# A change to a kernel

A Trainium2 kernel in Tile for eight cores. Each change is traced through the code before it is run; then its result is given, and at the end why.

## The inputs

From the reference program:

~~~python
D_MODEL = 2048
BATCH = 1
SEQ = 256
DEPTH = 2
Q_BLOCK = 128
ROPE_THETA = 500000.0
ROPE_FRACTION_DENOM = 4
NORM_EPS = 1e-6
A_HEADS = 4
A_QK_DIM = 64
A_V_DIM = 128
B_HEADS = 4
B_HEAD_DIM = 128
IDX_HEADS = 8
IDX_DIM = 64
IDX_TOPK_MAX = 256
C_HEADS = 8
C_NOPE_DIM = 128
C_ROPE_DIM = 64
C_QK_DIM = C_NOPE_DIM + C_ROPE_DIM
C_V_DIM = 128
C_KV_RANK = 512
N_BRANCHES = 3
A_OUT = A_HEADS * A_V_DIM
B_OUT = B_HEADS * B_HEAD_DIM
C_OUT = C_HEADS * C_V_DIM
MIX_WIDTH = A_OUT + B_OUT + C_OUT
IN_WIDTHS = (
    A_HEADS * 2 * A_QK_DIM,
    A_HEADS * 2 * A_QK_DIM,
    A_OUT,
    B_HEADS * B_HEAD_DIM,
    B_HEAD_DIM,
    B_HEAD_DIM,
    IDX_HEADS * IDX_DIM,
    IDX_DIM,
    IDX_HEADS,
    C_HEADS * C_QK_DIM,
    C_KV_RANK,
    C_ROPE_DIM,
    N_BRANCHES * D_MODEL,
)
IN_WIDTH = sum(IN_WIDTHS)
D_FF = ((8 * D_MODEL + 3 * 256 - 1) // (3 * 256)) * 256
kernel_name = 'hybrid_gated_diff_dsa_mla_block'
_drawn_inputs = setup_float32
def setup_float32(seed: int = 0) -> dict:
    key = jax.random.key(0)
    ks = jax.random.split(key, 20)
    def nrm(k, shape, scale):
        return jax.random.normal(k, shape, jnp.float32) * scale
    def gain(k, n):
        return 1.0 + 0.02 * jax.random.normal(k, (DEPTH, n), jnp.float32)
    return {
        'x': nrm(ks[0], (BATCH, SEQ, D_MODEL), 1.0),
        'attn_norm': gain(ks[1], D_MODEL),
        'w_in': nrm(ks[2], (DEPTH, D_MODEL, IN_WIDTH), D_MODEL ** -0.5),
        'a_q_norm': gain(ks[3], A_QK_DIM),
        'a_k_norm': gain(ks[4], A_QK_DIM),
        'a_lambda': nrm(ks[5], (DEPTH, 4, A_QK_DIM), 0.1),
        'a_sub_norm': gain(ks[6], A_V_DIM),
        'b_q_norm': gain(ks[7], B_HEAD_DIM),
        'b_k_norm': gain(ks[8], B_HEAD_DIM),
        'idx_k_norm': gain(ks[9], IDX_DIM),
        'c_q_norm': gain(ks[10], C_QK_DIM),
        'c_kv_norm': gain(ks[11], C_KV_RANK),
        'w_kv_b': nrm(ks[12], (DEPTH, C_KV_RANK, C_HEADS * (C_NOPE_DIM + C_V_DIM)), C_KV_RANK ** -0.5),
        'c_k_norm': gain(ks[13], C_QK_DIM),
        'w_branch': nrm(ks[14], (DEPTH, MIX_WIDTH, D_MODEL), MIX_WIDTH ** -0.5),
        'w_out': nrm(ks[15], (DEPTH, D_MODEL, D_MODEL), D_MODEL ** -0.5),
        'ffn_norm': gain(ks[16], D_MODEL),
        'w_gate_up': nrm(ks[17], (DEPTH, D_MODEL, 2 * D_FF), D_MODEL ** -0.5),
        'w_down': nrm(ks[18], (DEPTH, D_FF, D_MODEL), D_FF ** -0.5),
    }
def setup_float32(seed=0):
    import zlib
    import numpy as np
    out = dict(_drawn_inputs(seed))
    spreads = {}
    factors = {'attn_norm': 3.419,
     'a_q_norm': 8.0,
     'a_k_norm': 8.0,
     'a_sub_norm': 7.711,
     'b_q_norm': 8.0,
     'b_k_norm': 8.0,
     'idx_k_norm': 6.831,
     'c_q_norm': 8.0,
     'c_kv_norm': 8.0,
     'c_k_norm': 8.0,
     'ffn_norm': 2.701}
    for name, (base, spread) in spreads.items():
        noise = np.random.default_rng([zlib.crc32(name.encode()), seed]).standard_normal(out[name].shape)
        drawn = base * np.exp(spread * noise) if base else spread * noise
        out[name] = __import__('jax').numpy.asarray(drawn.astype(out[name].dtype))
    for name, factor in factors.items():
        out[name] = (out[name] * factor).astype(out[name].dtype)
    return out
def setup_inputs():
    return {k: jnp.asarray(v).astype(jnp.bfloat16) for k, v in setup_float32(0).items()}
~~~

## The kernel

This version passes the check below. Parts that the changes do not touch are left out, as marked.

~~~python
import math
import ml_dtypes
import numpy as np
import concourse.bass as bass
from concourse import mybir
BF = mybir.dt.bfloat16
F32 = mybir.dt.float32
F16 = mybir.dt.float16
A = mybir.AluOpType
AF = mybir.ActivationFunctionType
AX = mybir.AxisListType
ALL = ("core_a", "core_b", "hbm")
GROUPS = [list(range(8))]
D = 2048
# ... lines 15 to 48 left out
def _tables():
# ... lines 50 to 61 left out
    c2, s2 = _cs(64, 16, pos)
# ... lines 63 to 75 left out
    idb = np.eye(128, dtype=np.float32)
# ... lines 77 to 96 left out
def kernel(tc, ins, outs):
    nc = tc.nc
    pid = nc.sync.partition_id()
# ... lines 100 to 103 left out
    d_f16 = nc.inline_tensor(f16t, name="t_f16")
# ... lines 105 to 108 left out
    dma = nc.sync.dma_start
    from contextlib import ExitStack
    with ExitStack() as es:
        cpool = es.enter_context(tc.sbuf_pool(name="const", bufs=1))
        wpool = es.enter_context(tc.sbuf_pool(name="wts", bufs=NW))
        rpool = es.enter_context(tc.sbuf_pool(name="recv", bufs=1))
        kx = es.enter_context(tc.sbuf_pool(name="wkx", bufs=2))
        phase = ExitStack()
        def open_phase(name):
            return phase.enter_context(tc.sbuf_pool(name=name, bufs=1, reuse_waits="tile"))
        k1 = open_phase("start")
        pp = es.enter_context(tc.psum_pool(name="pp", bufs=1))
        def ps(tag, dt=F32, cols=512):
            return pp.tile([128, cols], dt, name="ps" + tag, tag=tag, bufs={"mm": 2, "sm": 2}.get(tag, 1))
        def mmt():
            return ps("mm")
# ... lines 125 to 130 stand in the diff
        nbf = bft.shape[1]
        tbf = cpool.tile([128, nbf], BF, name="tbf")
# ... lines 133 to 140 stand in the diff
        nc.vector.memset(one1[:], 1.0)
        one32 = cpool.tile([128, 128], F32, name="one32")
        nc.vector.memset(one32[:], 1.0)
        gr = cpool.tile([64, 128], BF, name="gr")
# ... lines 145 to 152 left out
        def wdma(out, in_):
            d = nc.sync.dma_start(out=out, in_=in_)
            if len(hist) >= WFREE:
                tc.add_manual_dep(d.ins, hist[-WD], mybir.DependencyInfo(mybir.DependencyClass.Sync, mybir.DependencyReason.DATA), reason="weight load depth")
            hist.append(d.ins.name)
        def load_rest(l, part, t=None):
# ... lines 159 to 184 left out
        def load_gu(l):
            w = w_gu[l]
            gs, us = [], []
# ... lines 188 to 198 left out
        def load_dn(l):
            t = []
            for q in range(3):
                g = wtile()
                for s in range(2):
                    kb = q * 2 + s
# ... lines 205 to 208 left out
        def load_kvb(l):
            w = cpool.tile([128, 4, 256], BF, name="wkvb")
            wdma(out=w[:], in_=kv(w_kv[l]))
            return w
        W = {}
# ... lines 214 to 248 stand in the diff
        W["kvb", 0] = load_kvb(0)
        xsh = cpool.tile([128, 2, 256], BF, name="xsh")
# ... lines 251 to 257 stand in the diff
            return tcm[:, o:o + n]
        id32, ones = T("id32"), one32[:]
        id16 = tf16[:]
        W["gates", 0] = load_gates(0)
        W["br", 0] = load_cols(w_br[0], None)
        W["out", 0] = load_cols(w_o[0], None)
# ... lines 264 to 270 stand in the diff
        g_t = cpool.tile([128, 3, 2, 256], F16, name="g_t")
        hbuf = rpool.tile([128, 8, 2, 256], F16, name="hbuf")
        st8 = rpool.tile([8, 256], F32, name="st8")
        def tt(eng, o, a, b, op):
            eng.tensor_tensor(out=o, in0=a, in1=b, op=op)
        def rsq(dst, ss, n, rows_, lo=0):
            nc.scalar.activation(dst, ss, AF.Ln, scale=1.0 / n, bias=eps[lo:lo + rows_])
            nc.scalar.activation(dst, dst, AF.Exp, scale=-0.5)
        def xchg(stream, pairs, outs_):
            with tc.collective(replica_groups=GROUPS, shared_outs=outs_, sems=1, stream=stream) as cc:
                (recv,) = cc.sems
                inc = 0
                for dst, src, kw in pairs:
                    inc += cc.remote_dma_broadcast_einops(dst, src, remote_sem=recv, **kw)
                cc.wait_inc(recv, inc, acquire=outs_)
        H = [slice(0, 128), slice(128, 256)]
        hlo_t = rpool.tile([128, 8, 2, 256], F16, name="hlo", tag="rAC")
        h16 = hbuf[:].rearrange("p r j t -> p (r j) t")
        hl16 = hlo_t[:].rearrange("p r j t -> p (r j) t")
# ... lines 290 to 310 stand in the diff
        def late_params():
            gp = smt(BF)
            nc.tensor.transpose(gp[:, 0:64], gr[:], idb[0:64, 0:64])
            nc.vector.tensor_copy(gT[:], gp[:, 0:64])
        def late_params2():
            for j in range(2):
                tp = smt(BF)
                for b in range(2):
                    nc.tensor.transpose(tp[:, H[b]], xsh[:, b, j * 128:(j + 1) * 128], idb)
                nc.scalar.activation(xs[:, j, :], tp[:, 0:256], AF.Copy)
            for l in range(2):
                li = 0.8 - 0.6 * math.exp(-0.3 * l)
                pr = cpool.tile([128, 2, 64], F32, name="lampr")
                lv = load_la(l)[:].rearrange("p (a b d) -> p a b d", a=2, b=2)
                tt(nc.gpsimd, pr[:], lv[:, :, 0, :], lv[:, :, 1, :], A.mult)
                sm = cpool.tile([128, 2], F32, name="lamsm")
                nc.vector.tensor_reduce(out=sm[:], in_=pr[:], axis=AX.X, op=A.add)
                ex = cpool.tile([128, 2], F32, name="lamex")
                nc.scalar.activation(ex[:], sm[:], AF.Exp)
                nl = cpool.tile([128, 1], F32, name=f"nlam{l}")
                tt(nc.vector, nl[:], ex[:, 1:2], ex[:, 0:1], A.subtract)
                nc.vector.tensor_scalar(nl[:], nl[:], 1.0, -li, A.mult, A.add)
                gs_ = cpool.tile([128, 1], F32, name=f"gsub{l}")
                nc.vector.tensor_scalar(gs_[:], G("sub", l), 1.0 - li, 0.0, A.mult, A.add)
                nlam[2 * l], nlam[2 * l + 1] = nl, gs_
        def send_h(h, gname, gl):
            hs = kx.tile([128, 2, 128], F16, name="hs")
            sqx = kx.tile([128, 2, 128], BF, name="sqx")
            for j in range(2):
                nc.scalar.activation(hs[:, j, :], xs[:, j, H[h]], AF.Copy, scale=G(gname, gl, j))
            tt(nc.vector, sqx[:], xs[:, :, H[h]], xs[:, :, H[h]], A.mult)
            sp = smt()
            for j in range(2):
                nc.tensor.matmul(sp[0:1, 0:128], oneb[:, 0:1], sqx[:, j, :], start=(j == 0), stop=(j == 1))
            sps = kx.tile([1, 128], F32, name="sps")
# ... lines 346 to 351 stand in the diff
        class Attn:
            pass
        def wsl(t, a, b):
            return lambda kb: t[:, kb, a:b]
        def attn_proj(l):
            first = l == 0
# ... lines 358 to 376 stand in the diff
                n = t1 - t0
                if j == 0:
# ... lines 379 to 385 stand in the diff
                    nc.vector.tensor_scalar(z[:], z[:], -40.0, 0.0, A.max, A.add)
# ... lines 387 to 393 stand in the diff
            nm = k.tile([128, n], F32, name="nm" + nm_)
            su = k.tile([128, n], F32, name="su" + nm_)
            for i, (a, b) in enumerate(blocks):
                nc.vector.tensor_reduce(out=nm[:, i:i + 1], in_=s[:, a:b], axis=AX.X, op=A.max, negate=True)
            nc.vector.tensor_scalar(nm[:], nm[:], scale, 0.0, A.mult, A.add)
            for i, (a, b) in enumerate(blocks):
                nc.scalar.activation(p[:, a:b], s[:, a:b], AF.Exp, bias=nm[:, i:i + 1], scale=scale, accum_out=su[:, i:i + 1])
# ... lines 401 to 420 stand in the diff
            QT = F32 if first else F16
            SQ = F32 if first else BF
            ET = F32 if first else F16
            one_, blk_ = (ones, T("blk")) if first else (oneb, blkb)
            rA_, rB_, rK_, rQ_, id_ = (T("rotA"), T("rotB"), T("rotK"), T("rotQ"), id32) if first else (rotAb, rotBb, rotKb, rotQb, idb)
            wkvb = W["kvb", l]
            done = set()
            def rope_in(x_, g, cos, sin, us, uc):
                nc.vector.scalar_tensor_tensor(out=us, in0=x_, scalar=g, in1=sin, op0=A.mult, op1=A.mult)
                nc.vector.scalar_tensor_tensor(out=uc, in0=x_, scalar=g, in1=cos, op0=A.mult, op1=A.mult)
            def rope_mm(dst, rot, id_, us, uc):
                nc.tensor.matmul(dst, rot, us, start=True, stop=False)
                nc.tensor.matmul(dst, id_, uc, start=False, stop=True)
# ... lines 434 to 441 stand in the diff
                ys = tl("ys", ET)
                tt(nc.vector, ys[:], S.p0[:, 0:256], rstd[:], A.mult)
                xchg("e1", [(e1[:], ys[:], dict(repeat="R p t -> S p R t"))], [e1[:]])
            def send_q():
                yq = tl("yq", ET)
                tt(nc.vector, yq[:], S.p1[:, 0:256], rstd[:], A.mult)
                xchg("q", [(rq[:], yq[:], dict(rearrange="R p (S t) -> S p R t"))], [rq[:]])
            yA = tl("yA", QT)
            yC = k.tile([128, 2, 256], QT, name="yC", tag="yC")
            def evac_a():
# ... lines 452 to 458 stand in the diff
                for b in range(2):
                    nc.tensor.matmul(rp[:, b:b + 1], rstd[:, H[b]], id32[:, 0:1], start=True, stop=True)
# ... lines 461 to 467 stand in the diff
                for i, (q, kk) in enumerate(parts):
                    nc.tensor.matmul(s[:, 0:128], q[:, 0:128], kk[:, 0:128], start=(i == 0), stop=False)
                nc.tensor.matmul(s[:, 0:128], idb, mkb, start=False, stop=True)
# ... lines 471 to 487 left out
            def chain_A():
                sq, rn = tl("Asq", SQ, tag="A1"), tl("Arn", tag="A1")
                us, uc = tl("Aus", QT, tag="A2"), tl("Auc", QT, tag="A3")
                nc.scalar.activation(sq[:], yA[:], AF.Square)
                rope_in(yA[:], G("A", l), T("cA"), T("sA"), us[:], uc[:])
                ss = ps("P2")
                nc.tensor.matmul(ss[:, 256:512], blk_, sq[:], start=True, stop=True)
                rsq(rn[:], ss[:, 256:512], 64, 128)
                rp = smt()
                rope_mm(rp[:, 0:256], rA_, id_, us[:], uc[:])
                qA = k.tile([64, 256], QT, name="qA", tag="A2")
                kA = k.tile([64, 256], QT, name="kA", tag="A3")
                tt(nc.vector, qA[:], rp[0:64, 0:256], rn[0:64], A.mult)
                tt(nc.vector, kA[:], rp[64:128, 0:256], rn[64:128], A.mult)
# ... lines 502 to 528 stand in the diff
                for kb in range(4):
                    nc.scalar.activation(chi[:, kb, :], e1[:, kb, :], AF.Copy, scale=G("ckv", l, kb))
                if first:
# ... lines 532 to 545 stand in the diff
                nc.vector.tensor_copy(rkc[:], pk[:, 256:258])
                for i in range(n):
# ... lines 548 to 585 stand in the diff
                nc.scalar.activation(sq2[64:128], e1[64:128, 6, :], AF.Square)
                rope_in(e1[:, 6, :], G("K", l), T("cK"), T("sK"), us[:], uc[:])
                nc.scalar.activation(sq[:], e1[:, 4, :], AF.Square)
                pi = ps("P1")
                nc.tensor.matmul(pi[64:128, 256:512], one_[64:128, 64:128], sq2[64:128], start=True, stop=True)
                rope_mm(pi[:, 0:256], rK_, id_, us[:], uc[:])
                rn2, rn = tl("Irn", tag="I1"), tl("Brn", tag="B1")
                rsq(rn2[64:128], pi[64:128, 256:512], 64, 64, lo=64)
                kI = tl("kI", QT, tag="I2")
# ... lines 595 to 601 left out
                pi = ps("P1")
# ... lines 603 to 614 left out
                pt = ps("P1", F16)
# ... lines 616 to 619 left out
            def chain_Bq():
                sq = tl("Qsq", SQ, tag="Q1")
                us, uc = tl("Qus", QT, tag="Q2"), tl("Quc", QT)
# ... lines 623 to 629 left out
                pq = ps("P0")
# ... lines 631 to 636 left out
                nc.scalar.activation(qI[64:128], pq[64:128, 0:256], AF.Copy)
                sel = k.tile([128, 2, 32], F32, name="sel")
                tt(nc.vector, sel[:], pq[:, 384:448].rearrange("p (g t) -> p g t", g=2), T("dm").unsqueeze(1).to_broadcast([128, 2, 32]), A.mult)
                rnq = k.tile([64, 4, 32], F32, name="rnq")
# ... lines 641 to 648 stand in the diff
                for g in range(2):
                    nc.tensor.matmul(pr[:, g * 256:(g + 1) * 256], qI[64:128, g * 128:(g + 1) * 128], kIs[0][64:128], start=True, stop=True)
                nc.scalar.activation(rel[:].rearrange("p g k -> p (g k)"), pr[:], AF.Relu)
                yield
                sc = ps("P0")
                for g in range(2):
                    nc.tensor.matmul(sc[0:32, 0:256], sel[:, g, :], rel[:, g, :], start=(g == 0), stop=(g == 1))
                wrk = k.tile([32, 256], F32, name="wrk")
                tt(nc.vector, wrk[:], sc[0:32, 0:256], tper[0:32, 2, :], A.add)
                m8 = k.tile([32, 8], F32, name="m8", bufs=2)
# ... lines 659 to 672 stand in the diff
                nc.tensor.matmul(sB[:, 0:256], repb[0:32, :], mB[:], start=False, stop=True)
                p = tl("pB", F16)
                softmax(sB, [(0, 256)], p, 128 ** -0.5, k, "B")
                yield
                pt = ps("P0", F16)
                for b in range(2):
                    nc.tensor.transpose(pt[:, H[b]], p[:, H[b]], id16)
                pts = tl("ptsB", F16)
                nc.scalar.activation(pts[:], pt[:, 0:256], AF.Copy)
                yield
# ... lines 683 to 753 stand in the diff
            F = Attn()
            acts = [kf.tile([128, 6, 128], F16, name=f"act{h}") for h in range(2)]
            rd = rpool.tile([128, 2, 8, 256], F16, name="rd", tag="e1")
# ... lines 757 to 780 left out
            def down(h):
                part = kf.tile([128, 2048], F16, name="part", bufs=2)
# ... lines 783 to 800 left out
            def reduce(h):
                pr = smt()
                for R in range(8):
                    nc.tensor.matmul(pr[:, 0:256], id16, rd[:, h, R, :], start=(R == 0), stop=(R == 7 and l == 0))
# ... lines 805 to 810 stand in the diff
                    fo = kx.tile([128, 256], BF, name="fo")
                    nc.vector.tensor_copy(fo[:], pr[:, 0:256])
                    xchg(f"o{h}", [(fin[:, h], fo[:], dict(repeat="R p c -> S p R c"))], [fin[:, h]])
                    nc.sync.dma_start(out=out[0, H[h], :].rearrange("p (r c) -> p r c", r=8), in_=fin[:, h])
            F.reduce = reduce
# ... lines 816 to 842 stand in the diff
        F = ffn(0, kf)
        W["rest", 1] = load_rest(1, 0)
        load_rest(1, 1, W["rest", 1])
# ... lines 846 to 859 left out
        S = attn_proj(1)
# ... lines 861 to 868 left out
        phase.close()
        S.k = open_phase("attn1")
# ... lines 871 to 891 stand in the diff
        fin = rpool.tile([128, 2, 8, 256], BF, name="fin", tag="rAC")
        F = ffn(1, kf)
# ... lines 894 to 901 left out
~~~

## The check

Each version is built for the chip and then run in the instruction-level simulator with its race detector on. The run must end, and the outputs must be finite and agree with the reference within bounds. A version can fail by a data race, a semaphore race, a deadlock, NaN or inf, wrong values, a read of memory that it has not written, or a refusal by the build. The simulator fills memory that was never written with NaN and refuses most reads of bytes that still belong to an earlier tile. Tile gives a tile its slot at its first write; tiles of one tag take their slots in the order in which the code first writes them, while other ready work may be reordered; a deadlock over slots is found when the kernel is built.

## Change 1, to the kernel above

~~~diff
--- before.py
+++ after.py
@@ -125,6 +125,8 @@
         def smt(dt=F32):
             return ps("sm", dt)
         nc.scalar.preload_act_table_set("natural_log_exp_and_others")
+        g0r = cpool.tile([16, 128], BF, name="g0r")
+        dma(out=g0r[:], in_=ins["attn_norm"][0].rearrange("(k p) -> k p", p=128))
         xn = [k1.tile([128, D], BF, name=f"xn{b}") for b in range(2)]
         for b in range(2):
             dma(out=xn[b][:], in_=x[0, b * 128:(b + 1) * 128, :])
@@ -133,8 +135,6 @@
         nc.gpsimd.dma_start(out=tbf[:], in_=d_bf[:, :])
         idb, mkb, repb, oneb, blkb, rotAb, rotBb = (tbf[:, i * 128:(i + 1) * 128] for i in range(7))
         rotKb, rotQb = tbf[:, 896:1024], tbf[:, 1024:1152]
-        g0r = cpool.tile([16, 128], BF, name="g0r")
-        nc.gpsimd.dma_start(out=g0r[:], in_=ins["attn_norm"][0].rearrange("(k p) -> k p", p=128))
         eps = cpool.tile([128, 1], F32, name="eps")
         nc.vector.memset(eps[:], 1e-6)
         one1 = cpool.tile([128, 1], F32, name="one1")
@@ -214,35 +214,37 @@
         W["rest", 0] = load_rest(0, 0)
         rows = {}
         r = 0
-        for l in range(2):
-            def put(name, n, src, c0=0, c1=128, eng=None):
-                nonlocal r
-                if n:
-                    rows[(name, l)] = r
-                    r += n
-                base = rows[(name, l)]
-                cnt = max(n, 1)
-                (eng or nc.gpsimd).dma_start(out=gr[base:base + cnt, c0:c1], in_=src)
-            put("A", 1, ins["a_q_norm"][l:l + 1, :], 0, 64)
-            put("A", 0, ins["a_k_norm"][l:l + 1, :], 64, 128)
-            put("bk", 1, ins["b_k_norm"][l:l + 1, :])
-            put("q0", 2, ins["b_q_norm"][l].rearrange("(s d) -> s d", s=2), 0, 64)
-            rows[("q1", l)] = rows[("q0", l)] + 1
-            put("K", 1, ins["c_k_norm"][l:l + 1, 0:64], 0, 64)
-            put("K", 0, ins["idx_k_norm"][l:l + 1, :], 64, 128)
-            put("cqr", 1, ins["c_q_norm"][l:l + 1, 0:64], 0, 64)
-            put("cqn", 1, ins["c_q_norm"][l:l + 1, 64:192])
-            put("ckn", 1, ins["c_k_norm"][l:l + 1, 64:192])
-            put("ckv", 4, ins["c_kv_norm"][l].rearrange("(k p) -> k p", p=128))
-            put("sub", 1, ins["a_sub_norm"][l:l + 1, :])
-        for l in range(2):
-            put("attn", 2, ins["attn_norm"][l].rearrange("(k p) -> k p", p=128)[bass.ds(pid * 2, 2), :], eng=nc.sync)
-            put("ffn", 2, ins["ffn_norm"][l].rearrange("(k p) -> k p", p=128)[bass.ds(pid * 2, 2), :], eng=nc.sync)
+        def put(name, n, src, c0=0, c1=128, eng=None):
+            nonlocal r
+            if n:
+                rows[name] = (r, n)
+                r += 2 * n
+            base, n = rows[name]
+            dst = gr[base:base + 2 * n, c0:c1]
+            (eng or nc.gpsimd).dma_start(out=dst, in_=src)
+        put("A", 1, ins["a_q_norm"][:, :], 0, 64)
+        put("A", 0, ins["a_k_norm"][:, :], 64, 128)
+        put("bk", 1, ins["b_k_norm"][:, :])
+        put("q", 2, ins["b_q_norm"].rearrange("l (s d) -> (l s) d", s=2), 0, 64)
+        put("K", 1, ins["c_k_norm"][:, 0:64], 0, 64)
+        put("K", 0, ins["idx_k_norm"][:, :], 64, 128)
+        put("ckv", 4, ins["c_kv_norm"].rearrange("l (k p) -> (l k) p", p=128))
+        put("cqr", 1, ins["c_q_norm"][:, 0:64], 0, 64)
+        put("cqn", 1, ins["c_q_norm"][:, 64:192])
+        put("ckn", 1, ins["c_k_norm"][:, 64:192])
+        put("sub", 1, ins["a_sub_norm"][:, :])
+        for nm_ in ("attn", "ffn"):
+            rows[nm_] = (r, 2)
+            r += 4
         assert r <= 64
         tcm = cpool.tile([128, common.shape[1]], F32, name="tcm")
         dma(out=tcm[:], in_=d_common[:, :])
         tf16 = cpool.tile([128, 128], F16, name="tf16")
-        nc.gpsimd.dma_start(out=tf16[:], in_=d_f16[:, :])
+        dma(out=tf16[:], in_=d_f16[:, :])
+        for nm_ in ("attn", "ffn"):
+            b_ = rows[nm_][0]
+            for l in range(2):
+                dma(out=gr[b_ + 2 * l:b_ + 2 * l + 2, :], in_=ins[nm_ + "_norm"][l].rearrange("(k p) -> k p", p=128)[bass.ds(pid * 2, 2), :])
         tper = cpool.tile([128, 3, 256], F32, name="tper")
         dma(out=tper[:], in_=d_per[bass.ds(pid, 1)].rearrange("a p k f -> (a p) k f"))
         load_rest(0, 1, W["rest", 0])
@@ -251,7 +253,7 @@
         dma(out=xsh[:], in_=x[0].rearrange("(b p) f -> p b f", p=128)[:, :, bass.ds(pid * 256, 256)])
         def load_la(l):
             la = cpool.tile([128, 256], BF, name=f"la{l}")
-            nc.gpsimd.dma_start(out=la[:], in_=ins["a_lambda"][l:l + 1].rearrange("a i d -> a (i d)").to_broadcast([128, 256]))
+            dma(out=la[:], in_=ins["a_lambda"][l:l + 1].rearrange("a i d -> a (i d)").to_broadcast([128, 256]))
             return la
         def T(k):
             o, n = off[k]
@@ -264,7 +266,7 @@
         gT = cpool.tile([128, 64], F32, name="gT")
         g0T = cpool.tile([128, 16], F32, name="g0T")
         def G(name, l, i=0, rows_=128, lo=0):
-            c = rows[(name, l)] + i
+            c = rows[name][0] + l * rows[name][1] + i
             return gT[lo:lo + rows_, c:c + 1]
         xs = cpool.tile([128, 2, 256], F32, name="xs")
         rstd = cpool.tile([128, 256], F32, name="rstd")
@@ -290,21 +292,26 @@
         gps = smt(BF)
         nc.tensor.transpose(gps[:, 0:16], g0r[:], idb[0:16, 0:16])
         nc.vector.tensor_copy(g0T[:], gps[:, 0:16])
-        ssn = k1.tile([128, 2], F32, name="ssn")
+        ssn = k1.tile([128, 2, 2], F32, name="ssn")
+        def squares(b):
+            hw = D // 2
+            ja = k1.tile([128, hw], BF, name="ja")
+            jb = k1.tile([128, hw], BF, name="jb")
+            nc.scalar.activation(ja[:], xn[b][:, 0:hw], AF.Square, accum_out=ssn[:, b, 0:1])
+            nc.vector.scalar_tensor_tensor(out=jb[:], in0=xn[b][:, hw:D], scalar=1.0, in1=xn[b][:, hw:D], op0=A.mult, op1=A.mult, accum_out=ssn[:, b, 1:2])
+        squares(0)
         for kb in range(16):
-            tp = ps("sm" if kb % 2 else "mm", BF)
+            tp = ps(("mm", "sm", "P2", "mm", "sm", "P3")[kb % 6], BF)
             for b in range(2):
                 nc.tensor.transpose(tp[:, H[b]], xn[b][:, kb * 128:(kb + 1) * 128], idb)
             nc.scalar.activation(h16[:, kb, :], tp[:, 0:256], AF.Copy, scale=g0T[:, kb:kb + 1])
             nc.vector.scalar_tensor_tensor(out=hl16[:, kb, :], in0=tp[:, 0:256], scalar=g0T[:, kb:kb + 1], in1=h16[:, kb, :], op0=A.mult, op1=A.subtract)
-        junk = k1.tile([128, D], BF, name="junk")
-        nc.scalar.activation(junk[:], xn[0][:], AF.Square, accum_out=ssn[:, 0:1])
-        junk2 = k1.tile([128, D], BF, name="junk2")
-        nc.vector.scalar_tensor_tensor(out=junk2[:], in0=xn[1][:], scalar=1.0, in1=xn[1][:], op0=A.mult, op1=A.mult, accum_out=ssn[:, 1:2])
+        squares(1)
         ssp = smt()
         for b in range(2):
             dg = k1.tile([128, 128], F32, name="dg", bufs=2)
-            nc.vector.tensor_scalar(dg[:], idb, ssn[:, b:b + 1], 0.0, A.mult, A.add)
+            nc.vector.tensor_scalar(dg[:], ones, ssn[:, b, 0:1], ssn[:, b, 1:2], A.mult, A.add)
+            tt(nc.vector, dg[:], dg[:], idb, A.mult)
             nc.tensor.matmul(ssp[:, H[b]], one32[:], dg[:], start=True, stop=True)
         rsq(rstd[:], ssp[:, 0:256], D, 128)
         nlam = [None] * 4
@@ -346,6 +353,7 @@
             nc.vector.tensor_copy(sps[:], sp[0:1, 0:128])
             xchg(f"h{h}", [(hbuf[:, :, :, H[h]], hs[:], dict(repeat="R p j t -> S p R j t")),
                        (st8[:, H[h]], sps[:], dict(repeat="R p t -> S (R p) t"))], [hbuf[:, :, :, H[h]], st8[:, H[h]]])
+        def recv_h(h):
             sg = smt()
             nc.tensor.matmul(sg[:, 0:128], ones[0:8, :], st8[:, H[h]], start=True, stop=True)
             rsq(rstd[:, H[h]], sg[:, 0:128], D, 128)
@@ -358,19 +366,22 @@
             wr, wg = W["rest", l], W["gates", l]
             S = Attn()
             S.p0, S.p1, S.p2, S.p3 = ps("P0"), ps("P1"), ps("P2"), ps("P3")
-            def mm(dst, wf, a, b, hl):
+            S.pcr = mmt()[0:64, 0:256] if first else S.p0[0:64, 256:512]
+            def mm(dst, wf, a, b, hl, part=None):
                 n = 32 if (hl and first) else 16
                 for i in range(n):
+                    if part is not None and i // 16 != part:
+                        continue
                     hh = h16 if i < 16 else hl16
                     nc.tensor.matmul(dst, wf(i % 16), hh[:, i % 16, a:b], start=(i == 0), stop=(i == n - 1))
             S.S = lambda a, b: mm(S.p0[:, a:b], wsl(wr[0], 0, 128), a, b, True)
             S.q = lambda a, b: mm(S.p1[:, a:b], wsl(wr[1], 0, 128), a, b, True)
             S.a = lambda a, b: mm(S.p2[:, a:b], wsl(wr[0], 128, 256), a, b, True)
-            S.cn = lambda a, b: mm(S.p3[:, a:b], wsl(wr[2], 64, 192), a, b, True)
-            S.cr = lambda a, b: mm(S.p0[0:64, 256 + a:256 + b], wsl(wr[2], 0, 64), a, b, True)
+            S.cn = lambda a, b, part=None: mm(S.p3[:, a:b], wsl(wr[2], 64, 192), a, b, True, part)
+            S.cr = lambda a, b, part=None: mm(S.pcr[:, a:b], wsl(wr[2], 0, 64), a, b, True, part)
             def v(b):
                 for kb in range(16):
-                    nc.tensor.matmul(S.p1[:, 256 + b * 128:384 + b * 128], h16[:, kb, H[b]], wr[1][:, kb, 128:256], start=(kb == 0), stop=(kb == 15))
+                    nc.tensor.matmul(S.p3[:, 256 + b * 128:384 + b * 128], h16[:, kb, H[b]], wr[1][:, kb, 128:256], start=(kb == 0), stop=(kb == 15))
             S.v = v
             S.pg = {}
             def gate(b, j, t0, t1):
@@ -379,7 +390,9 @@
                     S.pg[b, t0] = mmt()
                 pg = S.pg[b, t0]
                 mm(pg[:, j * n:(j + 1) * n], wsl(wg[b], j * 128, (j + 1) * 128), t0, t1, False)
-                if j == 1:
+            def gate_out(b, t0, t1):
+                    n = t1 - t0
+                    pg = S.pg[b, t0]
                     z = S.k.tile([128, 2, n], F16, name=f"zg{n}", bufs=2)
                     e = S.k.tile([128, 2, n], F32, name=f"eg{n}", bufs=2)
                     tt(nc.vector, z[:], pg[:, 0:2 * n].rearrange("p (j t) -> p j t", j=2), rstd[:, t0:t1].unsqueeze(1).to_broadcast([128, 2, n]), A.mult)
@@ -387,7 +400,7 @@
                     nc.scalar.activation(e[:], z[:], AF.Exp, scale=-1.0)
                     nc.scalar.activation(e[:], e[:], AF.Ln, bias=one1[:])
                     nc.scalar.activation(g_t[:, b, :, t0:t1], e[:], AF.Exp, scale=-1.0)
-            S.gate = gate
+            S.gate, S.gate_out = gate, gate_out
             return S
         def softmax(s, blocks, p, scale, k, nm_):
             n = len(blocks)
@@ -401,20 +414,9 @@
             nc.vector.reciprocal(su[:], su[:])
             for i, (a, b) in enumerate(blocks):
                 nc.vector.tensor_scalar(p[:, a:b], p[:, a:b], su[:, i:i + 1], 0.0, A.mult, A.add)
-        def rr(chains, fillers, hot=()):
-            chains = list(chains)
-            while chains or fillers:
-                for c in list(chains):
-                    try:
-                        if hot and c in hot:
-                            with tc.high_priority():
-                                next(c)
-                        else:
-                            next(c)
-                    except StopIteration:
-                        chains.remove(c)
-                if fillers:
-                    fillers.pop(0)()
+        def adv(*chains):
+            for c in chains:
+                next(c, None)
         def attn(l, S, pre):
             first = l == 0
             k = S.k
@@ -434,8 +436,9 @@
             e1 = rpool.tile([128, 8, 256], ET, name="e1", tag="e1")
             rq = rpool.tile([128, 8, 32], ET, name="rq")
             rAC = rpool.tile([128, 2, 8, 256], F16, name="rAC", tag="rAC")
-            rA, rC = rAC[:, 0], rAC[:, 1]
-            rB = rpool.tile([128, 4, 256], F16, name="rB")
+            rAB, rC = rAC[:, 0], rAC[:, 1]
+            rA = rpool.tile([128, 8, 32], F16, name="rA")
+            oAB = k.tile([128, 8, 32], F16, name="oAB")
             def tl(name, dt=F32, cols=256, **kw):
                 return k.tile([128, cols], dt, name=name, **kw)
             def send_e1():
@@ -452,7 +455,7 @@
                 tt(nc.vector, yA[:], S.p2[:, 0:256], rstd[:], A.mult)
             def evac_c():
                 tt(nc.vector, yC[:, 0, :], S.p3[:, 0:256], rstd[:], A.mult)
-                tt(nc.vector, yC[0:64, 1, :], S.p0[0:64, 256:512], rstd[0:64], A.mult)
+                tt(nc.vector, yC[0:64, 1, :], S.pcr, rstd[0:64], A.mult)
             vA = k.tile([128, 2, 128], F16, name="vA")
             def evac_v():
                 rp = smt()
@@ -461,7 +464,7 @@
                 rcol = k.tile([128, 2], F32, name="rcol")
                 nc.vector.tensor_copy(rcol[:], rp[:, 0:2])
                 for b in range(2):
-                    nc.scalar.activation(vA[:, b, :], S.p1[:, 256 + b * 128:384 + b * 128], AF.Copy, scale=rcol[:, b:b + 1])
+                    nc.scalar.activation(vA[:, b, :], S.p3[:, 256 + b * 128:384 + b * 128], AF.Copy, scale=rcol[:, b:b + 1])
             def attention(parts, v, scale, dst, tag, nm_):
                 s = ps(tag)
                 np_ = len(parts)
@@ -502,27 +505,39 @@
                 yield
                 oA = tl("oA", F16)
                 yield from attention([(qA[:], kA[:])], vA[:], 64 ** -0.5, oA[:], "P2", "A")
-                xchg("a", [(rA, oA[:], dict(repeat="R p t -> S p R t"))], [rA])
-                done.add("A")
+                xchg("a", [(rA[:], oA[:], dict(rearrange="R p (S t) -> S p R t"))], [rA[:]])
+                yield
+                rAv = rA[:].rearrange("p (h s) t -> p h s t", s=2)
+                dd = k.tile([128, 4, 32], F32, name="dd")
+                nc.vector.scalar_tensor_tensor(out=dd[:], in0=rAv[:, :, 1, :], scalar=nlam[2 * l][:], in1=rAv[:, :, 0, :], op0=A.mult, op1=A.add)
+                sqd = k.tile([128, 128], F32, name="sqd")
+                nc.scalar.activation(sqd[:], dd[:].rearrange("p h t -> p (h t)"), AF.Square)
+                ss = ps("P2")
+                nc.tensor.matmul(ss[:, 0:128], ones, sqd[:], start=True, stop=True)
+                rnd = k.tile([128, 4, 32], F32, name="rnd")
+                rsq(rnd[:].rearrange("p h t -> p (h t)"), ss[:, 0:128], 128, 128)
+                nc.vector.scalar_tensor_tensor(out=oAB[:, 0:4, :], in0=dd[:], scalar=nlam[2 * l + 1][:], in1=rnd[:], op0=A.mult, op1=A.mult)
             krr = k.tile([64, 256], QT, name="krr")
             s2k = k.tile([64, 256], SQ, name="s2k")
-            def chain_C():
-                qCn, qCr = tl("qCn", QT), k.tile([64, 256], QT, name="qCr")
-                kCn, kCr = tl("kCn", QT), k.tile([64, 256], QT, name="kCr")
-                s1, s2 = tl("Csq", SQ, tag="C1"), tl("Csq2", SQ, tag="C2")
-                us, uc = tl("Cus", QT, tag="C3"), tl("Cuc", QT, tag="C4")
+            qCn, qCr = tl("qCn", QT), k.tile([64, 256], QT, name="qCr")
+            kCn, kCr = tl("kCn", QT), k.tile([64, 256], QT, name="kCr")
+            vC = k.tile([128, 2, 128], F16, name="vC")
+            def chain_Cq():
+                s1, s2 = tl("Csq", SQ, tag="Cs"), tl("Csq2", SQ, tag="Cs2")
+                us, uc = tl("Cus", QT, tag="Cu"), tl("Cuc", QT, tag="Cs2")
                 nc.scalar.activation(s1[:], yC[:, 0, :], AF.Square)
                 nc.scalar.activation(s2[0:64], yC[0:64, 1, :], AF.Square)
                 rope_in(yC[0:64, 1, :], G("cqr", l, 0, 64), T("cK")[0:64], T("sK")[0:64], us[0:64], uc[0:64])
                 pc = ps("P3")
                 nc.tensor.matmul(pc[:, 0:256], one_, s1[:], start=True, stop=False)
                 nc.tensor.matmul(pc[:, 0:256], one_[0:64, :], s2[0:64], start=False, stop=True)
-                rn = tl("Crn", tag="C5")
+                rn = tl("Crn", tag="Cs")
                 rsq(rn[:], pc[:, 0:256], 192, 128)
                 rope_mm(pc[0:64, 256:512], rK_[0:64, 0:64], id_[0:64, 0:64], us[0:64], uc[0:64])
                 nc.vector.scalar_tensor_tensor(out=qCn[:], in0=yC[:, 0, :], scalar=G("cqn", l), in1=rn[:], op0=A.mult, op1=A.mult)
                 tt(nc.vector, qCr[:], pc[0:64, 256:512], rn[0:64], A.mult)
                 yield
+            def chain_Ck():
                 sqk = k.tile([128, 4, 256], BF, name="sqk", tag="big2")
                 nc.scalar.activation(sqk[:], e1[:, 0:4, :], AF.Square)
                 chi = k.tile([128, 4, 256], F16, name="chi", tag="chi")
@@ -532,14 +547,14 @@
                     clo = k.tile([128, 4, 256], F16, name="clo", tag="big2")
                     for kb in range(4):
                         nc.vector.scalar_tensor_tensor(out=clo[:, kb, :], in0=e1[:, kb, :], scalar=G("ckv", l, kb), in1=chi[:, kb, :], op0=A.mult, op1=A.subtract)
-                ss = ps("P3")
+                ss = ps("P1")
                 for kb in range(4):
                     nc.tensor.matmul(ss[:, 0:256], oneb, sqk[:, kb, :], start=(kb == 0), stop=(kb == 3))
                 rkv = tl("Crkv", tag="C1")
                 rsq(rkv[:], ss[:, 0:256], 512, 128)
                 yield
                 n = 8 if first else 4
-                pk = ps("P3")
+                pk = ps("P1")
                 for b in range(2):
                     nc.tensor.matmul(pk[:, 256 + b:257 + b], rkv[:, H[b]], id32[:, 0:1], start=True, stop=True)
                 rkc = k.tile([128, 2], F32, name="rkc")
@@ -548,38 +563,38 @@
                     nc.tensor.matmul(pk[:, 0:256], wkvb[:, i % 4, 0:128], (chi if i < 4 else clo)[:, i % 4, :], start=(i == 0), stop=(i == n - 1))
                 kn = tl("kn", QT, tag="C2")
                 tt(nc.vector, kn[:], pk[:, 0:256], rkv[:], A.mult)
-                pv = ps("P3")
+                pv = ps("P1")
                 for b in range(2):
                     for kb in range(4):
                         nc.tensor.matmul(pv[:, H[b]], chi[:, kb, H[b]], wkvb[:, kb, 128:256], start=(kb == 0), stop=(kb == 3))
-                vC = k.tile([128, 2, 128], F16, name="vC")
                 for b in range(2):
                     nc.scalar.activation(vC[:, b, :], pv[:, H[b]], AF.Copy, scale=rkc[:, b:b + 1])
                 yield
                 s1 = tl("Csqk", SQ, tag="C3")
                 nc.scalar.activation(s1[:], kn[:], AF.Square)
-                ss = ps("P3")
+                ss = ps("P1")
                 nc.tensor.matmul(ss[:, 0:256], one_, s1[:], start=True, stop=False)
                 nc.tensor.matmul(ss[:, 0:256], one_[0:64, :], s2k[:], start=False, stop=True)
                 rn = tl("Crnk", tag="C5")
                 rsq(rn[:], ss[:, 0:256], 192, 128)
                 nc.vector.scalar_tensor_tensor(out=kCn[:], in0=kn[:], scalar=G("ckn", l), in1=rn[:], op0=A.mult, op1=A.mult)
                 tt(nc.vector, kCr[:], krr[:], rn[0:64], A.mult)
-                yield
+            def chain_C():
                 oC = tl("oC", F16)
                 yield from attention([(qCn[:], kCn[:]), (qCr[:], kCr[:])], vC[:], 192 ** -0.5, oC[:], "P3", "C")
                 xchg("c", [(rC, oC[:], dict(repeat="R p t -> S p R t"))], [rC])
-                done.add("C")
             kB = k.tile([64, 2, 256], QT, name="kB")
             kIs = []
             vB = k.tile([128, 2, 128], F16, name="vB")
             gq = k.tile([128, 2, 256], F32, name="gq")
-            nc.gpsimd.tensor_copy(gq[64:128], tper[64:128, 0:2, :])
-            for i in range(2):
-                for s_ in range(2):
-                    v_ = [t_[0:64, i, :].rearrange("p (h s t) -> p h s t", s=2, t=32)[:, :, s_, :] for t_ in (gq, tper)]
-                    nc.gpsimd.tensor_scalar(v_[0], v_[1], G(f"q{s_}", l, 0, 64), 0.0, A.mult, A.add)
+            def make_gq():
+                nc.gpsimd.tensor_copy(gq[64:128], tper[64:128, 0:2, :])
+                for i in range(2):
+                    for s_ in range(2):
+                        v_ = [t_[0:64, i, :].rearrange("p (h s t) -> p h s t", s=2, t=32)[:, :, s_, :] for t_ in (gq, tper)]
+                        nc.gpsimd.tensor_scalar(v_[0], v_[1], G("q", l, s_, 64), 0.0, A.mult, A.add)
             def chain_Bk():
+                make_gq()
                 sq, sq2 = tl("Bsq", SQ, tag="B1"), tl("Isq", SQ, tag="I1")
                 us, uc = tl("Ius", QT, tag="I2"), tl("Iuc", QT)
                 us2, uc2 = tl("Bus", QT), tl("Buc", QT)
@@ -641,8 +656,6 @@
                 rsq(rnq[:].rearrange("p h t -> p (h t)"), pq[0:64, 256:384], 128, 64)
                 qf = k.tile([64, 2, 4, 32], QT, name="qf")
                 tt(nc.vector, qf[:], pq[0:64, 0:256].rearrange("p (h s t) -> p s h t", s=2, t=32), rnq[:].unsqueeze(1).to_broadcast([64, 2, 4, 32]), A.mult)
-                while "kI" not in done:
-                    yield
                 yield
                 rel = k.tile([128, 2, 256], F32, name="rel", tag="rel")
                 pr = ps("P0")
@@ -659,14 +672,12 @@
                 for it in range(8):
                     nc.vector.max(out=m8[:], in_=wrk[:])
                     nc.vector.match_replace(out=wrk[:], in_to_replace=m8[:], in_values=wrk[:], imm_value=-3.0e38)
-                    if it % 2:
+                    if it % 2 and it < 7:
                         yield
                 nsel = k.tile([32, 256], F32, name="nsel", tag="Q2")
                 nc.vector.tensor_scalar(nsel[:], wrk[:], -2.0e38, NEG, A.is_gt, A.mult)
                 mB = k.tile([32, 256], BF, name="mB")
                 tt(nc.vector, mB[:], nsel[:], tper[0:32, 2, :], A.add)
-                while "Bk" not in done:
-                    yield
                 sB = ps("P0")
                 for s_ in range(2):
                     nc.tensor.matmul(sB[:, 0:256], qf[:, s_].rearrange("p h t -> p (h t)"), kB[:, s_, :], start=(s_ == 0), stop=False)
@@ -683,71 +694,44 @@
                 ob = ps("P0")
                 for b in range(2):
                     nc.tensor.matmul(ob[:, 0:128], vB[:, b, :], pts[:, H[b]], start=(b == 0), stop=(b == 1))
-                oB = k.tile([128, 4, 32], F16, name="oB")
-                nc.scalar.activation(oB[:].rearrange("p h t -> p (h t)"), ob[:, 0:128], AF.Copy)
-                xchg("b", [(rB[:], oB[:], dict(repeat="R p h t -> S p h (R t)"))], [rB[:]])
-            aN = k.tile([128, 4, 256], F16, name="aN")
-            macs = []
+                nc.scalar.activation(oAB[:, 4:8, :].rearrange("p h t -> p (h t)"), ob[:, 0:128], AF.Copy)
+                xchg("b", [(rAB, oAB[:], dict(repeat="R p h t -> S p h (R t)"))], [rAB])
             wbr = W["br", l]
-            def chain_M():
-                while not ("A" in done):
-                    yield
-                yield
-                yield
-                for h in range(2):
-                    rAv = rA.rearrange("p (h s) t -> p h s t", s=2)
-                    dd = k.tile([128, 4, 128], F32, name="dd", tag="yC")
-                    nc.vector.scalar_tensor_tensor(out=dd[:], in0=rAv[:, :, 1, H[h]], scalar=nlam[2 * l][:], in1=rAv[:, :, 0, H[h]], op0=A.mult, op1=A.add)
-                    sqd = k.tile([128, 4, 128], BF, name="sqd")
-                    nc.scalar.activation(sqd[:], dd[:], AF.Square)
-                    ss = smt()
-                    nc.tensor.matmul(ss[:], oneb, sqd[:].rearrange("p h t -> p (h t)"), start=True, stop=True)
-                    rnd = k.tile([128, 4, 128], F32, name="rnd", tag="big2")
-                    rsq(rnd[:].rearrange("p h t -> p (h t)"), ss[:], 128, 128)
-                    nc.vector.scalar_tensor_tensor(out=aN[:, :, H[h]], in0=dd[:], scalar=nlam[2 * l + 1][:], in1=rnd[:], op0=A.mult, op1=A.mult)
-                    yield
-                while not ("C" in done):
-                    yield
-                yield
+            ME = mybir.EngineType
+            with tc.manual_schedule(engines={ME.PE, ME.DVE, ME.Activation}):
+                pre(send_e1, send_q, evac_a, evac_c, evac_v, chain_A(), chain_Bk(), chain_Bq(), chain_Cq(), chain_Ck(), chain_C())
+                rM = rpool.tile([128, 8, 2, 256], F16, name="rM", tag="e1")
+                wo = W["out", l]
                 mac = k.tile([128, 2, 256], F32, name="mac", tag="chi")
-                macs.append(mac)
                 for h in range(2):
                     pb = mmt()
                     for j in range(2):
-                        J = slice(j * 128, (j + 1) * 128)
-                        for i in range(4):
-                            nc.tensor.matmul(pb[:, J], wbr[:, i, J], aN[:, i, H[h]], start=(i == 0), stop=(i == 3))
+                        for i in range(8):
+                            nc.tensor.matmul(pb[:, j * 128:(j + 1) * 128], wbr[:, 8 + i, j * 128:(j + 1) * 128], rC[:, i, H[h]], start=(i == 0), stop=(i == 7))
+                    tt(nc.vector, mac[:, :, H[h]], pb[:, 0:256].rearrange("p (j t) -> p j t", j=2), g_t[:, 2, :, H[h]], A.mult)
+                for h in range(2):
+                    pb = ps(("P0", "P1")[h])
                     for j in range(2):
                         J = slice(j * 128, (j + 1) * 128)
-                        for i in range(8):
-                            nc.tensor.matmul(pb[:, 256 + j * 128:384 + j * 128], wbr[:, 8 + i, J], rC[:, i, H[h]], start=(i == 0), stop=(i == 7))
-                    mt = k.tile([128, 2, 2, 128], F32, name="mt", tag="rel")
-                    tt(nc.vector, mt[:, 0], pb[:, 0:256].rearrange("p (j t) -> p j t", j=2), g_t[:, 0, :, H[h]], A.mult)
-                    tt(nc.vector, mt[:, 1], pb[:, 256:512].rearrange("p (j t) -> p j t", j=2), g_t[:, 2, :, H[h]], A.mult)
-                    tt(nc.vector, mac[:, :, H[h]], mt[:, 0], mt[:, 1], A.add)
-                    yield
-            pre(send_e1, send_q, evac_a, evac_c, evac_v, chain_Bk, chain_Bq, chain_A, chain_C, chain_M)
-            rM = rpool.tile([128, 8, 2, 256], F16, name="rM", tag="e1")
-            wo = W["out", l]
+                        for br in range(2):
+                            for i in range(4):
+                                nc.tensor.matmul(pb[:, br * 256 + j * 128:br * 256 + (j + 1) * 128], wbr[:, br * 4 + i, J], rAB[:, br * 4 + i, H[h]], start=(i == 0), stop=(i == 3))
+                    mg = k.tile([128, 2, 128], F16, name="mg", bufs=2)
+                    mb = k.tile([128, 2, 2, 128], F32, name="mb")
+                    tt(nc.vector, mb[:], pb[:].rearrange("p (b j t) -> p b j t", b=2, j=2), g_t[:, 0:2, :, H[h]], A.mult)
+                    tt(nc.vector, mb[:, 0], mb[:, 0], mac[:, :, H[h]], A.add)
+                    tt(nc.vector, mg[:], mb[:, 0], mb[:, 1], A.add)
+                    xchg(f"m{h}", [(rM[:, :, :, H[h]], mg[:], dict(repeat="R p j t -> S p R j t"))], [rM[:, :, :, H[h]]])
+                rMv = rM[:].rearrange("p r j t -> p (r j) t")
+                for h in range(2):
+                    po = mmt()
+                    for j in range(2):
+                        for kb in range(16):
+                            nc.tensor.matmul(po[:, j * 128:(j + 1) * 128], wo[:, kb, j * 128:(j + 1) * 128], rMv[:, kb, H[h]], start=(kb == 0), stop=(kb == 15))
+                    tt(nc.vector, xs[:, :, H[h]], xs[:, :, H[h]], po[:, 0:256].rearrange("p (j t) -> p j t", j=2), A.add)
+                    send_h(h, "ffn", l)
             for h in range(2):
-                pb = mmt()
-                for j in range(2):
-                    J = slice(j * 128, (j + 1) * 128)
-                    for i in range(4):
-                        nc.tensor.matmul(pb[:, J], wbr[:, 4 + i, J], rB[:, i, H[h]], start=(i == 0), stop=(i == 3))
-                mg = k.tile([128, 2, 128], F16, name="mg", bufs=2)
-                mb = k.tile([128, 2, 128], F32, name="mb")
-                tt(nc.vector, mb[:], pb[:, 0:256].rearrange("p (j t) -> p j t", j=2), g_t[:, 1, :, H[h]], A.mult)
-                tt(nc.vector, mg[:], mb[:], macs[0][:, :, H[h]], A.add)
-                xchg(f"m{h}", [(rM[:, :, :, H[h]], mg[:], dict(repeat="R p j t -> S p R j t"))], [rM[:, :, :, H[h]]])
-            rMv = rM[:].rearrange("p r j t -> p (r j) t")
-            for h in range(2):
-                po = mmt()
-                for j in range(2):
-                    for kb in range(16):
-                        nc.tensor.matmul(po[:, j * 128:(j + 1) * 128], wo[:, kb, j * 128:(j + 1) * 128], rMv[:, kb, H[h]], start=(kb == 0), stop=(kb == 15))
-                tt(nc.vector, xs[:, :, H[h]], xs[:, :, H[h]], po[:, 0:256].rearrange("p (j t) -> p j t", j=2), A.add)
-                send_h(h, "ffn", l)
+                recv_h(h)
         def ffn(l, kf):
             gs, us = W["gu", l]
             wd = W["dn", l]
@@ -805,6 +789,7 @@
                 if l == 0:
                     tt(nc.vector, xs[:, :, H[h]], xs[:, :, H[h]], pr[:, 0:256].rearrange("p (j t) -> p j t", j=2), A.add)
                     send_h(h, "attn", 1)
+                    recv_h(h)
                 else:
                     for j in range(2):
                         nc.tensor.matmul(pr[:, j * 128:(j + 1) * 128], xs[:, j, H[h]], id32, start=False, stop=(j == 1))
@@ -816,27 +801,48 @@
             return F
         S = attn_proj(0)
         S.S(0, 256)
-        late_params()
         phase.close()
         S.k = open_phase("attn0")
         W["gu", 0] = load_gu(0)
         W["dn", 0] = load_dn(0)
-        def pre0(send_e1, send_q, evac_a, evac_c, evac_v, cBk, cBq, cA, cC, cM):
+        def pre0(send_e1, send_q, evac_a, evac_c, evac_v, cA, cBk, cBq, cCq, cCk, cC):
+            R = (0, 256)
             send_e1()
-            S.q(0, 256)
+            S.q(*R)
             send_q()
-            S.a(0, 256)
+            S.a(*R)
+            late_params()
             evac_a()
-            A_, Bk, Bq = cA(), cBk(), cBq()
-            late_params2()
-            S.cn(0, 256)
-            S.cr(0, 256)
-            evac_c()
+            adv(cA, cBk)
+            S.cn(*R, 0)
+            S.cn(*R, 1)
+            adv(cBk, cBq, cA)
             S.v(0)
             S.v(1)
             evac_v()
-            fill = [lambda b=b, j=j: S.gate(b, j, 0, 256) for b in range(3) for j in range(2)]
-            rr([Bk, Bq, A_, cC(), cM()], fill, (Bk, Bq))
+            adv(cBk, cBq, cA)
+            S.cr(*R, 0)
+            adv(cBq, cA, cCk)
+            S.cr(*R, 1)
+            evac_c()
+            late_params2()
+            adv(cBq, cCk)
+            S.gate(0, 0, *R)
+            adv(cBq, cCk, cCq)
+            S.gate(0, 1, *R)
+            adv(cBq, cC)
+            S.gate(1, 0, *R)
+            S.gate_out(0, *R)
+            adv(cA, cC)
+            S.gate(1, 1, *R)
+            adv(cBq, cC)
+            S.gate(2, 0, *R)
+            S.gate_out(1, *R)
+            adv(cBq)
+            S.gate(2, 1, *R)
+            adv(cBq)
+            adv(cA, cBk, cBq, cCq, cCk, cC)
+            S.gate_out(2, *R)
         attn(0, S, pre0)
         phase.close()
         kf = open_phase("ffn0")
@@ -871,21 +877,44 @@
         for b in range(3):
             for j in range(2):
                 S.gate(b, j, 0, 128)
-        def pre1(send_e1, send_q, evac_a, evac_c, evac_v, cBk, cBq, cA, cC, cM):
-            S.S(128, 256)
+            S.gate_out(b, 0, 128)
+        def pre1(send_e1, send_q, evac_a, evac_c, evac_v, cA, cBk, cBq, cCq, cCk, cC):
+            R = (128, 256)
+            S.S(*R)
             send_e1()
-            S.q(128, 256)
+            S.q(*R)
             send_q()
-            S.a(128, 256)
+            S.a(*R)
             evac_a()
-            A_, Bk, Bq = cA(), cBk(), cBq()
-            S.cn(128, 256)
-            S.cr(128, 256)
+            S.cn(*R)
+            S.cr(*R)
             evac_c()
+            adv(cA)
             S.v(1)
             evac_v()
-            fill = [lambda b=b, j=j: S.gate(b, j, 128, 256) for b in range(3) for j in range(2)]
-            rr([Bk, Bq, A_, cC(), cM()], fill, (Bk, Bq))
+            adv(cCq)
+            adv(cA)
+            S.gate(0, 0, *R)
+            adv(cBk, cA)
+            S.gate(0, 1, *R)
+            adv(cBq, cBk, cA)
+            S.gate(1, 0, *R)
+            S.gate_out(0, *R)
+            adv(cBq, cBk)
+            S.gate(1, 1, *R)
+            adv(cBq, cCk)
+            S.gate(2, 0, *R)
+            S.gate_out(1, *R)
+            adv(cBq, cCk)
+            S.gate(2, 1, *R)
+            adv(cBq, cCk)
+            S.gate_out(2, *R)
+            adv(cBq, cC)
+            adv(cA)
+            adv(cBq, cC)
+            adv(cBq, cC)
+            adv(cBq)
+            adv(cA, cBk, cBq, cCq, cCk, cC)
         attn(1, S, pre1)
         phase.close()
         kf = open_phase("ffn1")
~~~

### Trace

1. The diff, hunk by hunk.
 - `g0r` loads earlier and on the sync queue; `tf16` and `la` also move to the sync queue.
 - `put` writes both layers at once; `rows[name] = (r, n)`; `G` indexes `rows[name][0] + l * rows[name][1] + i`.
 - Start phase: `ssn` becomes [128, 2, 2], `ja`/`jb` replace the junk tiles, transposes rotate over mm, sm, P2, P3, and `dg` is formed in two ops.
 - `send_h` loses its tail to `recv_h`.
 - `S.pcr` is an mm tile in layer 0; `v` moves from P1 to P3; `mm` gets `part`; `gate_out` is split off.
 - `rr` becomes `adv`; the `done` waits go.
 - `rA` becomes [128, 8, 32]; `oAB` and `rAB` carry A and B together.
 - chain C splits into Cq (P3), Ck (P1) and C (P3), with new tags Cs, Cs2, Cu.
 - The mixing moves to mm, P0 and P1; a `manual_schedule` covers PE, DVE and Activation.
 - `pre0` and `pre1` are fixed advance lists.

2. Gain rows. A 0:2, bk 2:4, q 4:8, K 8:10, ckv 10:18, cqr 18:20, cqn 20:22, ckn 22:24, sub 24:26, attn 26:30, ffn 30:34. The end is 34, within 64. For l=1, `G("ckv", 1, 3)` gives 10+4+3=17, the last row of `"l (k p) -> (l k) p"`. `G("q", 1, 1, 64)` gives 4+2+1=7, the row (l=1, s=1). `put("K", 0, ...)` reads back (8, 1) and writes rows 8:10, columns 64:128. The norm rows land at `b_ + 2 * l`, matching n=2. Rows and columns of `gr` that no DMA fills were transposed before too; any fill for them would stand among lines 145 to 152, left out, and the set of holes has not grown in size (34 rows used either way).

3. When is `gT` written against its first use? `late_params()` now runs after `S.a(*R)`, and the first `G` reads from it are in `chain_A` and `make_gq()`, both reached through the following `adv(cA, cBk)`. `gq` would have read too early at its old place, but `make_gq` is now called in `chain_Bk`. Closed.

4. Start phase. `squares(0)` writes `ssn[:, 0, 0:1]` and `[:, 0, 1:2]`; `squares(1)` the other two. `dg = ones * s0 + s1`, then times `idb`, puts s0+s1 on the diagonal. Both pointer scalars are F32, so they share a dtype, as the Trainium skill's page on DVE scalar operands requires of two in one instruction. Column sums through `one32` broadcast the token sums. All four columns are written before use. P2 and P3 tiles here are read by ACT and DVE before `S.p2` and `S.p3` get first writes.

5. Split accumulation in `pcr`. Part 0 issues i=0..15 with start at 0; part 1 issues 16..31, stop at 31, with other chains in between. Does another start clear its bits? The Trainium skill's PSUM page says a first matmul clears the whole bank over the written quadrants. `pcr` owns an mm tile, and the next mm tile is `gate(0, 0)`, written after `evac_c`. The chain matmuls between the two parts use P0, P1 and P2. For P3, parts 0 and 1 of `cn` are adjacent and finish before `v(0)` starts at columns 256; cleared bits leave finished data alone. Closed.

6. PSUM slots under in-order engines: is any old tile read after a new one of its tag is first written?
 - P3, layer 0: `S.p3` is last read by `evac_c`; the next P3 tile is in `chain_Cq`, advanced three calls later.
 - P0, layer 0: `S.p0` is last read by `send_e1`, since `pcr` is elsewhere; Bq then takes P0. Layer 1: `pcr` is `S.p0[0:64, 256:512]`, read by `evac_c` before any `adv(cBq)`.
 - P1: `send_q` reads it; Bk follows. Ck starts after Bk has had three advances.
 - P2: `evac_a`, then A.
 - mm: pg0 and pg1 fill two slots; `gate(2, 0)` needs pg0, and `gate_out(0, *R)` stands before it. pg1's `gate_out` precedes the mixing tile, and so does pg2's.
Closed for printed tiles.

7. Tag `Cs2`: `s2` and `uc` share one slot, and `rope_in` writes `uc` before the matmul reading `s2` in the text. Does DVE wait on PE while PE waits on DVE? PE order is matmul(s1), matmul(s2), then `rope_mm`. The first two need only ACT's squares and the free P3 bank, not `uc`. PE reads `s2`, the slot frees, DVE writes `uc`, PE goes on. `clo` against `sqk` on `big2` has the same shape: the `ss` matmuls need only `sqk` and P1. There is no cycle if the schedule keeps order per engine, which the `engines=` set suggests. Tag `Cs`: `rn` is written after `s1` is read.

8. Do all generators finish, now that `adv` gives one `next` per call?
 - Ck has three segments; it gets three advances before the first `adv(... cC)` in both layers. Cq has one.
 - Bq has eight printed segments (before rel; rel; three in the search; softmax; transposes; output); ten advances exist in each layer.
 - A has three fixed segments plus the yields of `attention`, left out; it gets six advances, C four. Two such yields, the pattern of Bq's tail, give five and three.
Completion holds for up to three yields.

9. `nlam` is None until `late_params2()`. In layer 0, A has four advances before it and the `dd` segment would be the fifth, given two yields. The deciding lines 471 to 487 are left out; layer 1 also gives four advances and then a separate late `adv(cA)`, consistent with this count.

10. `oAB`: channels 0:4 by `chain_A`'s last segment, 4:8 by Bq's last. With two yields A's fifth advance precedes Bq's eighth in both layers, so the exchange reads written bytes. `vA` is written by `evac_v` before A's third advance in both layers.

11. `kIs[0]` without its wait. Layer 0: Bk has had two advances before Bq's second (three before its third). Layer 1: two before Bq's second. The append lies in or near lines 595 to 601, left out, and the two-stage Bk start fits. `kB` is needed only at Bq's sixth segment, after three Bk advances.

12. Exchange shapes. `oA` [128, 256] as `R p (S t)` gives t=32, received as `rA` [128, 8, 32], the form used for q. Index R is (h s), so `dd` is [128, 4, 32]. `oAB` goes to `p h (R t)` = [128, 8, 256] = `rAC[:, 0]`. Weights: `br * 4 + i` covers 0..7 and `8 + i` covers C. `mb[:, 0]` plus `mac` plus `mb[:, 1]` is the full gated sum. `rAC` shares its slot with `hlo`, whose last read is `cr` part 1; the first `rAC` write is the c exchange, later.

13. `recv_h` follows both sends in `attn` and each send in `reduce`, so `rstd` is refreshed before the next products. Space: attention pool +1792 bytes (Cs/Cs2/Cu against C4 +2048, `mb` +1024, `oAB`/`dd`/`sqd`/`rnd` +2048, minus `aN` 2048, old `sqd` 1024, `oB` 256), receive pool -1536. Net +256 bytes, small.

14. Weighing. No printed line gives a certain fault. The riskiest new accesses are the `oAB` read in the b exchange and the `nlam` read, closed by `adv(cA, cC)` after `late_params2()` and before Bq's last advance, resting on two yields in `attention`. Next is the reused `Cs2` slot, closed by PE's independence from `uc`. The forecast is a pass, with leftover risk in those two.

Verdict before the run: it passes the check (chance of passing: 75 in 100).

### Result

The version passed the check.

## Why change 1 passed

A near version read memory that it had not written, or went out of bounds:

~~~text
concourse.bass_interp.WorkerFailure: Worker process crashed during simulation: 3 (exit code 1), 5 (exit code 1), 8 (exit code 1)
Worker 3 raised RuntimeError: Attempt to read data for sbuf tensor gT_186 (id: 27) accessed memory that's uninitialized
(The other workers' errors are in this exception's `raised`, and on stderr.)
~~~

From that version to this one:

~~~diff
--- before.py
+++ after.py
@@ -588,10 +588,12 @@
             vB = k.tile([128, 2, 128], F16, name="vB")
             gq = k.tile([128, 2, 256], F32, name="gq")
-            nc.gpsimd.tensor_copy(gq[64:128], tper[64:128, 0:2, :])
-            for i in range(2):
-                for s_ in range(2):
-                    v_ = [t_[0:64, i, :].rearrange("p (h s t) -> p h s t", s=2, t=32)[:, :, s_, :] for t_ in (gq, tper)]
-                    nc.gpsimd.tensor_scalar(v_[0], v_[1], G("q", l, s_, 64), 0.0, A.mult, A.add)
+            def make_gq():
+                nc.gpsimd.tensor_copy(gq[64:128], tper[64:128, 0:2, :])
+                for i in range(2):
+                    for s_ in range(2):
+                        v_ = [t_[0:64, i, :].rearrange("p (h s t) -> p h s t", s=2, t=32)[:, :, s_, :] for t_ in (gq, tper)]
+                        nc.gpsimd.tensor_scalar(v_[0], v_[1], G("q", l, s_, 64), 0.0, A.mult, A.add)
             def chain_Bk():
+                make_gq()
                 sq, sq2 = tl("Bsq", SQ, tag="B1"), tl("Isq", SQ, tag="I1")
                 us, uc = tl("Ius", QT, tag="I2"), tl("Iuc", QT)
~~~

The place most likely to break was the moved parameter set-up. `late_params()` is the only printed writer of `gT`, through `nc.vector.tensor_copy(gT[:], gp[:, 0:64])`, and the change moves it from before `phase.close()` into `pre0`, which `attn` calls late in its body. In the near version the `gq` lines stood directly in `attn`'s body, above the `pre(...)` call. Their Pool `tensor_scalar` takes `G("q", l, s_, 64)`, a column of `gT`. Tile orders accesses by the program order in which they are traced, so in layer 0 that read came before the only write and nothing made it wait. The simulator, which fills unwritten memory with NaN, reported exactly that: "sbuf tensor gT_186 ... accessed memory that's uninitialized".

In the passing version the same lines sit in `def make_gq():`, called as the first statement of the generator `chain_Bk`. Calling `chain_Bk()` runs nothing; the body starts at the first `next`, in `adv(cA, cBk)`. In `pre0` that line follows `late_params()` and `evac_a()`, so `gT` is written first. `chain_A`'s reads of `G("A", l)` are held back by the same line. Rule from the code and the message: a read must be traced after the write.

On a chip. No chip run of this version is shown, and a pass in the simulator leaves that open.

The trace in hindsight. The forecast was right, and step 3 decided it: it names the old place of `gq` as too early and closes on `adv(cA, cBk)`. Step 1, "the start phase ... rotate over mm, sm, P2, P3", holds. Step 8 recounts right: the seven printed yields of `chain_Bq` bound eight printed segments, and each layer gives Bq ten advances, nine before the final `adv` call and that call itself; a yield in the left-out lines would add a segment. Step 11 miscounts layer 0: `adv(cBk, cBq, cA)` advances Bk first, so Bk has had two advances before Bq's first and three before its second, one more than the step allows; its count for layer 1 is right. Step 6 is loose in "advanced three calls later": in layer 0 `chain_Cq` is advanced by the second `adv` call after `evac_c()`, which is still after the last read of `S.p3`. Steps 8, 9 and 10 rest on left-out yields of `attention`, step 11 on the unseen append to `kIs`. The pass settles that `nlam`, `oAB` and `kIs` are filled in time.

To carry over. When a change moves the only write of a shared tile into a later callback, list every read of it, helper reads such as `G(...)` included, and check that each is traced after the write; code in a generator body counts from its first `next`.
